# A change to a kernel

A Trainium2 kernel in Tile. Each change is traced through the code before it is run; then its result is given, and at the end why.

## The inputs

From the reference program:

~~~python
D_MODEL = 1024
BATCH = 1
SEQ = 1024
DEPTH = 1
GRID_W = 64
CTX_LEN = 256
N_HEADS_M = 4
D_MLSTM = 1024
HEAD_DIM_M = D_MLSTM // N_HEADS_M
MLSTM_CHUNK = 128
CONV_W = 3
N_GROUPS_S = 4
D_SGU = 1024
GROUP_DIM_S = D_SGU // N_GROUPS_S
SGU_CHUNK = 128
D_FF = 2816
N_MOD = 9
POS_BASE = 10000.0
F_BIAS_LO = 3.0
F_BIAS_HI = 6.0
EPS = 1e-6
PROJ_SIZES = (D_MLSTM, D_MLSTM, D_MLSTM, 4 * N_HEADS_M, D_MLSTM, D_SGU, D_SGU, D_MODEL, D_MODEL)
N_STATE_PIECES = 4
D_PROJ = sum(PROJ_SIZES)
kernel_name = 'hybrid_mlstm_sgu_macaron_block'
_drawn_inputs = setup_inputs
def setup_inputs(seed: int = 0) -> dict:
    key = jax.random.key(seed)
    ks = jax.random.split(key, 28)
    f32 = jnp.float32
    L = DEPTH
    def nrm(k, shape, s):
        return jax.random.normal(k, shape, f32) * s
    def gain(k, shape):
        return 1.0 + 0.05 * jax.random.normal(k, shape, f32)
    i_bias = nrm(ks[10], (L, 2, N_HEADS_M), 0.1)
    f_bias = jnp.linspace(F_BIAS_LO, F_BIAS_HI, N_HEADS_M, dtype=f32) + nrm(ks[11], (L, 2, N_HEADS_M), 0.1)
    return {
        'x': nrm(ks[0], (BATCH, SEQ, D_MODEL), 1.0),
        'c': nrm(ks[1], (BATCH, D_MODEL), 1.0),
        'ctx': nrm(ks[2], (BATCH, CTX_LEN, D_MODEL), 1.0),
        'c_ctx': nrm(ks[3], (D_MODEL,), 1.0),
        'w_ada': nrm(ks[4], (L, D_MODEL, N_MOD * D_MODEL), 0.5 * D_MODEL ** -0.5),
        'b_ada': nrm(ks[5], (L, N_MOD * D_MODEL), 0.01),
        'g_ffn1': gain(ks[6], (L, D_MODEL)),
        'w_ffn1_in': nrm(ks[7], (L, D_MODEL, 2 * D_FF), D_MODEL ** -0.5),
        'w_ffn1_out': nrm(ks[8], (L, D_FF, D_MODEL), D_FF ** -0.5),
        'g_mix': gain(ks[9], (L, D_MODEL)),
        'w_in': nrm(ks[12], (L, D_MODEL, D_PROJ), D_MODEL ** -0.5),
        'b_gates': jnp.stack([i_bias, f_bias], axis=2).reshape(L, 4 * N_HEADS_M),
        'conv_qk_w': nrm(ks[13], (L, CONV_W, 2 * D_MLSTM), CONV_W ** -0.5),
        'conv_qk_b': nrm(ks[14], (L, 2 * D_MLSTM), 0.01),
        'g_head': gain(ks[15], (L, D_MLSTM)),
        'g_sgu': gain(ks[16], (L, D_SGU)),
        'w_s': nrm(ks[17], (L, N_GROUPS_S, SGU_CHUNK, SGU_CHUNK), SGU_CHUNK ** -0.5),
        'b_s': 1.0 + nrm(ks[18], (L, N_GROUPS_S, SGU_CHUNK), 0.1),
        'w_branch_a': nrm(ks[19], (L, D_MLSTM, D_MODEL), D_MLSTM ** -0.5),
        'w_branch_b': nrm(ks[20], (L, D_SGU, D_MODEL), D_SGU ** -0.5),
        'w_out': nrm(ks[21], (L, D_MODEL, D_MODEL), D_MODEL ** -0.5),
        'g_ffn2': gain(ks[22], (L, D_MODEL)),
        'w_ffn2_in': nrm(ks[23], (L, D_MODEL, 2 * D_FF), D_MODEL ** -0.5),
        'w_ffn2_out': nrm(ks[24], (L, D_FF, D_MODEL), D_FF ** -0.5),
        'g_final': gain(ks[25], (D_MODEL,)),
    }
def setup_inputs(seed=0):
    import zlib
    import numpy as np
    out = dict(_drawn_inputs(seed))
    spreads = {}
    factors = {'ctx': 8.0,
     'c_ctx': 6.7,
     'b_ada': 7.727,
     'g_ffn1': 8.0,
     'g_mix': 5.962,
     'conv_qk_w': 63.08,
     'conv_qk_b': 64.0,
     'g_head': 64.0,
     'g_sgu': 8.0,
     'b_s': 6.049,
     'g_ffn2': 8.0}
    for name, (base, spread) in spreads.items():
        noise = np.random.default_rng([zlib.crc32(name.encode()), seed]).standard_normal(out[name].shape)
        drawn = base * np.exp(spread * noise) if base else spread * noise
        out[name] = __import__('jax').numpy.asarray(drawn.astype(out[name].dtype))
    for name, factor in factors.items():
        out[name] = (out[name] * factor).astype(out[name].dtype)
    return out
~~~

## The kernel

This version passes the check below. Parts that the changes do not touch are left out, as marked.

~~~python
from collections import deque
from contextlib import ExitStack
import numpy as np
import concourse.bass as bass
import concourse.tile as tile
from concourse import mybir
F32 = mybir.dt.float32
F32R = mybir.dt.float32r
I32 = mybir.dt.int32
AF = mybir.ActivationFunctionType
ALU = mybir.AluOpType
PSUM = bass.MemoryType.PSUM
DRAM = bass.MemoryType.DRAM
D = 1024
SEQ = 1024
CTX = 256
DFF = 2816
NH = 4
HD = 256
NKT = D // 128
NF = DFF // 128
EPS = 1e-6
BIG = 1e30
NFP = NF // 2
# ... lines 25 to 39 left out
    ctx = ExitStack()
    with ctx:
        _build(ctx, tc, nc, a, out)
def _build(ctx, tc, nc, a, out):
    V, S, G, T = nc.vector, nc.scalar, nc.gpsimd, nc.tensor
    def pool(name, **kw):
        return ctx.enter_context(tc.tile_pool(name=name, bufs=1, reuse_waits="tile", **kw))
# ... lines 47 to 49 left out
    ps = pool("ps", space=PSUM)
    dr = pool("dram", space=DRAM)
    hsp = dr.tile([2, NKT, 128, 512], F32, name="hsp")
# ... lines 53 to 65 left out
    ones = cp.tile([128, 128], F32, name="ones")
# ... lines 67 to 75 left out
    def t2(name, dt=F32, shape=(128, 512)):
        return tp.tile(list(shape), dt, name=name, tag="t2", bufs=12)
    def mm_ps(name):
# ... lines 79 to 110 stand in the diff
    todo = deque()
    def nop():
        pass
    credit = [0]
    def pump(w):
        credit[0] = min(credit[0] + w, 512) if todo else 0
        while todo and credit[0] >= 512:
            f = todo.popleft()
            credit[0] -= COST(f)
            f()
    def flush():
        while todo:
            todo.popleft()()
# ... lines 124 to 131 left out
    def wk(hl, k, w=128, o=0):
        return hl[:, 0, o + k * w:o + (k + 1) * w], hl[:, 1, o + k * w:o + (k + 1) * w]
    def proj(pt, wl, pgs):
        mm3(pt, [wk(wl, k) + (pgs[k][:, 0, :], pgs[k][:, 1, :]) for k in range(NKT)])
    def hnpage(tb, name):
        return hnp.tile([128, 2, 512], F32R, name=name, tag=f"pg{tb}", bufs=8)
    class Norm:
        act = False
        def __init__(self, h, nt, eng, alt=1):
            self.h, self.nt, self.eng, self.alt = h, nt, eng, alt
        def sq(self, d, first=None):
# ... lines 143 to 150 left out
        def sums(self, nj):
            p4 = sm_ps("p4")
            for j in range(nj):
                T.matmul(p4[:, j:j + 1], self.acc[:, j * 128:(j + 1) * 128], ones[:, 0:1], start=True, stop=True)
            return p4
        def rstd(self):
            nj = self.nt // 128
            p4 = self.sums(nj)
            y = rsqrt(p4[:, :nj], nj, 1.0 / D, self.act)
            self.diag = t2("diag")
            for j in range(nj):
                V.tensor_scalar(self.diag[:, j * 128:(j + 1) * 128], ident, y[:, j:j + 1], None, ALU.mult)
        def bcast(self):
            rb = sm_ps("rb")
            T.matmul(rb[:, :self.nt], ones, self.diag[:, :self.nt], start=True, stop=True)
            self.rb = rb[:, :self.nt]
# ... lines 167 to 181 left out
        def queue(self, sc, sh, pages, off=0, gap=(6, 4), cost=512):
            todo.extend([nop] * gap[0] + [self.rstd] + [nop] * gap[1] + [self.bcast])
            for d in range(NKT):
                def f(d=d):
                    pg = pages[d]
                    self.mod(d, sc, sh, pg[:, 0, off:off + self.nt], pg[:, 1, off:off + self.nt])
                f.cost = cost
                todo.append(f)
# ... lines 190 to 193 left out
    class Tail(Norm):
        act = True
        def __init__(self, h, acc, nt):
            super().__init__(h, nt, V)
            self.p4 = sm_ps("p4")
            for j in range(nt // 128):
                T.matmul(self.p4[:, j:j + 1], acc[:, j * 128:(j + 1) * 128], ones[:, 0:1], start=j == 0, stop=False,
                         skip_group_check=True)
        def sq(self, d, last):
            sq = t2("sq")
            S.activation(sq[:, :self.nt], self.h[d], AF.Square)
            for j in range(self.nt // 128):
                T.matmul(self.p4[:, j:j + 1], sq[:, j * 128:(j + 1) * 128], ones[:, 0:1], start=False, stop=last,
# ... lines 207 to 212 stand in the diff
            self.pages = {}
        def put(self, alloc, p, k, src):
            pg = alloc(p)
            split(pg, src)
            self.pages.setdefault(p, {})[k] = pg
        def ready(self, p):
            return len(self.pages.get(p, ())) == 4
        def early(self, alloc, p, k):
            self.put(alloc, p, k, self.lo[k if p == 1 else k + 4])
        def late(self, alloc, half, pairs=False):
            x1, x2, y1, y2 = self.lo[:4], self.lo[4:], self.hi[:4], self.hi[4:]
            def sub(eng, dst, a_, b_):
                return lambda: eng.tensor_tensor(dst, a_, b_, ALU.subtract)
# ... lines 226 to 241 stand in the diff
            return res
# ... lines 243 to 253 stand in the diff
            self.s = {}
            self.u = {}
            self.g = {}
        def fill(self):
            while self.order and self.held < self.depth:
                self.load()
        def half(self, f, i):
            s = self.s.setdefault(f, {})
            if i not in s:
                s[i] = self.raw(f)
                nc.sync.dma_start(s[i], a[self.name][2 * f + i])
            return s[i][:, 0:512], s[i][:, 512:1024]
        def presum(self, f):
# ... lines 267 to 269 left out
            G.tensor_tensor(s1, b1, b2, ALU.add)
            G.tensor_tensor(b1, a1, b1, ALU.subtract)
        def load(self):
            f, p = key = self.order.popleft()
# ... lines 274 to 279 stand in the diff
                s = self.s[f]
                if p in (5, 6) and "s1" not in s:
# ... lines 282 to 290 left out
            self.held += 1
            if p == 3:
                del self.s[f]
        def prod(self, pt, f, p, pages, first):
# ... lines 295 to 311 stand in the diff
                u[bank] = mm_ps("qa") if bank == "A" or bank == "B" and f in self.head else sm_ps("qb")
            pt = u[bank]
            self.prod(pt, f, p, pages, first)
# ... lines 315 to 322 left out
                V.tensor_add(u["y2"], u["p1"], pt)
                V.tensor_add(u["y2"], u["y2"], u["C"])
# ... lines 325 to 329 left out
                V.tensor_mul(u["x1"], u["x1"], u["p1"])
# ... lines 331 to 334 left out
                V.tensor_mul(x2, x2, u["y2"])
                self.out(f, u["x1"], x2, store)
                del self.u[f]
        def out(self, f, lo, hi, store):
# ... lines 339 to 345 left out
            def sub(d, x, y):
                return lambda: V.tensor_tensor(d, x, y, ALU.subtract)
            def st(p, t):
                return lambda: store(p, kp, t)
            for fn in (st(2, lo), sub(lo1, hi1, lo1), st(5, lo1), sub(mid, hi, lo1), sub(hi1, hi, hi1), st(7, hi1),
                       st(6, mid), sub(lo, lo, mid), st(4, lo), st(3, hi)):
                fn.cost = 1152
# ... lines 353 to 360 stand in the diff
            self.ready = deque()
        def fill(self):
            while self.order and len(self.ready) < self.depth:
                self.load()
# ... lines 365 to 369 left out
        def load(self):
# ... lines 371 to 379 left out
            else:
# ... lines 381 to 388 left out
                src = {4: a22, 7: a21, 6: a11, 5: a22, 3: a12}[p]
            w = self.wring()
            split(w, src)
            if p == 4:
                V.tensor_tensor(a22, a22, a21, ALU.add)
# ... lines 394 to 400 stand in the diff
                if grp:
                    pts = [(sm_ps if p in (4, 6) else mm_ps)("po") for _ in range(4)]
                def tile_(pt, kp, m, w, g, cs=slice(0, 512)):
                    sl = slice(m * 128, (m + 1) * 128)
                    for i, (x, y) in enumerate(((0, 0), (0, 1), (1, 0))):
                        T.matmul(pt[:, cs], w[:, x, sl], g[:, y, cs], start=grp and kp == 0 and i == 0,
                                 stop=kp == NFP - 1 and i == 2, skip_group_check=not grp)
# ... lines 408 to 430 stand in the diff
    fx = pool("fx", side="right")
    def fxpage(name, dt=F32R, shape=(128, 2, 512)):
        return fx.tile(list(shape), dt, name=name, tag="fx", bufs=12)
    def fpage(p):
        if p in (1, 2):
# ... lines 436 to 455 stand in the diff
        def head(self):
            s1s = [fxpage("s1s", F32) for _ in range(2)]
            s1v = deque(pg[:, i, :] for pg in s1s for i in range(2))
# ... lines 459 to 464 stand in the diff
                self.q.half(f, i)
                if i:
                    self.q.presum(f)
        def rpage(self, name, shape=(128, 2, 512), dt=F32R):
            return self.rg.tile(list(shape), dt, name=name, tag="ring2", bufs=self.ring2)
        def ring(self):
            i = self.n
            self.n += 1
            if self.rg is None or i % (4 + self.ring2) < 4:
                return xpage("ring", "ring", (128, 2, 512), F32R)
# ... lines 475 to 481 stand in the diff
                nc.sync.dma_start(self.fsp[p][kp], t)
        def gate(self, items, tick=None):
            self.fsp = {p: dr.tile([NFP, 128, 512], F32, name=f"fsp{self.nm}{p}") for p in SEQ if p not in HLP}
            self.hlsp = {p: dr.tile([NFP, 128, 2, 512], F32, name=f"fsp{self.nm}{p}") for p in HLP}
            q, F = self.q, self.F
            q.raw = lambda f: xpage("raw", "rawq")
# ... lines 488 to 494 stand in the diff
                    self.rg = self.c.enter_context(tc.tile_pool(name="rg" + self.nm, bufs=1, side="right", reuse_waits="tile"))
                    self.n = 0
                    q.depth = 4 + self.ring2
                    q.sums = lambda n: self.rg.tile([128, 512], F32, name=n, tag="sums", bufs=2)
                q.step(f, p, F.pages, self.store)
# ... lines 500 to 517 stand in the diff
                n_.act = True
            X, Y = [None] * 4, [None] * 4
            def acc(tb, d, src, sq=None):
                V.scalar_tensor_tensor(hv[tb][d], src, gate[:, d:d + 1], hv[tb][d], ALU.mult, ALU.add)
# ... lines 522 to 582 left out
    def rsqrt(src, n, scale, act=False):
# ... lines 584 to 592 left out
        for _ in range(1 if act else 3):
# ... lines 594 to 600 left out
    mods = cp.tile([128, 9, 2, 8], F32, name="mods")
# ... lines 602 to 651 left out
    QW = 1024 // NQ
    QD = QW // 128
    KP = 512 // QW
    def ada_pages(qt):
        pages = []
        for kp in range(NKT // KP):
            pg = hnp.tile([128, KP, 2, QW], F32, name="adapg", tag=f"pg{1 - qt // 2}", bufs=8)
# ... lines 659 to 672 left out
        pc = sm_ps("adc")
        for i in range(2 * QD):
            T.matmul(pc[:, 2 * i:2 * i + 2], row[:, i * 128:(i + 1) * 128], ident[0:2, 0:2], start=True, stop=True)
        sl = slice(qt * QD, (qt + 1) * QD)
# ... lines 677 to 681 left out
    smod = cp.tile([128, 3, 2, 8], F32, name="smod")
    def scale_mod(i, m, q, g, sl=slice(0, 8)):
        V.scalar_tensor_tensor(smod[:, i, q, sl], mods[:, m, q, sl], 1.0, vs_(g)[:, sl], ALU.add, ALU.mult)
    hgate = cp.tile([128, 2, 2, 8], F32, name="hgate")
    def half_gate(i, m, q):
        V.tensor_scalar(hgate[:, i, q, :], mods[:, m, q, :], 0.5, None, ALU.mult)
# ... lines 688 to 696 stand in the diff
    def load_c(hc):
        for d in range(NKT):
            nc.sync.dma_start(hc[d], a["cT"][d])
    def add_pos(tb, d):
        hv = h[tb][d].rearrange("p (r c) -> p r c", c=64)
# ... lines 702 to 704 left out
            o = 64 + (d - 4) * 64
            pv = pos[:, o:o + 64].unsqueeze(1).to_broadcast([128, 8, 64])
# ... lines 707 to 716 stand in the diff
    hncp = [fxpage("hnc", F32R, (128, 2, 2, 256)) for _ in range(4)]
    hnc = [hncp[d // 2][:, d % 2] for d in range(NKT)]
    nct = Norm(hc, 256, V)
# ... lines 720 to 729 left out
    for qt in range(NQ):
        if qt:
            ada_out(qt, prs[qt])
        for d in range(qt * QD, (qt + 1) * QD):
# ... lines 734 to 780 stand in the diff
        def tile(self, *args, **kw):
            return A.rg.tile(*args, **kw)
    def background():
        yield from ada_steps(adapg1, Rg(), 2, (0, 1))
        for q in range(2):
            half_gate(0, 2, q)
        yield from ada_steps(adapg1, Rg(), 3, (0, 1))
        yield from ada_steps(adapg1, Rg(), 4, (0, 1))
        for q in range(2):
            scale_mod(1, 4, q, "g_mix")
# ... lines 791 to 868 stand in the diff
            flexes.pop()[0].close()
        es = ExitStack()
        flexes.append((es, es.enter_context(tc.tile_pool(name=name, bufs=1, side="right", reuse_waits="tile"))))
    def fl(tag, name, shape, dt, bufs):
        return flexes[-1][1].tile(list(shape), dt, name=name, tag=tag, bufs=bufs)
# ... lines 874 to 876 left out
        up = False
    class Stream:
        def __init__(self):
            self.q, self.ready, self.extra, self.n = deque(), deque(), 0, 0
# ... lines 881 to 898 left out
        def run(self, n, hook=None):
            for i in range(n):
                if not self.ready:
                    self.fill()
                run, hl = self.ready.popleft()
                run(hl)
                self.fill()
                if hook is not None:
                    hook(i)
# ... lines 908 to 912 left out
    st = Stream()
# ... lines 914 to 919 left out
        def __init__(self, name, emit, early):
            self.name, self.emit = name, emit
            self.r = {}
            self.bar = Bar()
            for i in range(4, 8) if early else ():
                self.get(i, raw2)
# ... lines 926 to 983 left out
    class Pair:
        def __init__(self, name, i, emit, ctx_emit=None):
            self.name, self.i, self.emit, self.ctx_emit = name, i, emit, ctx_emit
            self.steps = PSEQ if ctx_emit is None else PSEQ[:1] + (8,) + PSEQ[1:]
# ... lines 988 to 1001 left out
        def prod(self, p, hl):
# ... lines 1003 to 1044 left out
            elif p == 6:
                V.tensor_add(self.x, self.x, pt)
                emit(self.i, 1, 0, self.x, self.B)
# ... lines 1048 to 1054 stand in the diff
            for k in range(4):
                st.q.append((lambda p=p, k=k: r.load(p, k), lambda hl, p=p, k=k: r.prod(p, k, hl)))
# ... lines 1057 to 1066 stand in the diff
        for p in pr.steps:
            st.q.append((lambda p=p: pr.load(p), lambda hl, p=p: pr.prod(p, hl)))
        return len(pr.steps)
    def plus(dst, x, pt, func=AF.Copy):
# ... lines 1071 to 1075 left out
                S.activation(dst, dst, func)
    def emit_v(half, j, m, x, pt):
# ... lines 1078 to 1084 stand in the diff
                def run(hl, k=k, j=j):
                    for i in range(2):
                        if k == 0:
                            cv[i, j] = sm_ps("pvc")
                        for n, (x, y) in enumerate(THREE):
                            T.matmul(cv[i, j], hnc[k][:, x, i * 128:(i + 1) * 128], hl[:, y, :], start=k == 0 and n == 0,
                                     stop=k == NKT - 1 and n == 2)
                        pump(512)
                        if k == NKT - 1:
# ... lines 1094 to 1100 stand in the diff
        S.activation(dst, pre, AF.Identity, bias=vc("conv_b", ct), scale=w[1])
        V.scalar_tensor_tensor(dst[:, 1:n], pre[:, 0:n - 1], w[0], dst[:, 1:n], ALU.mult, ALU.add)
        V.scalar_tensor_tensor(dst[:, 0:n - 1], pre[:, 1:n], w[2], dst[:, 0:n - 1], ALU.mult, ALU.add)
# ... lines 1104 to 1124 left out
    def emit_sig(dram):
        def emit(i, j, half, x, pt):
            t = t2("sg")
            plus(t, x, pt, AF.Sigmoid)
# ... lines 1129 to 1141 stand in the diff
    nc.sync.dma_start(bgB, a["b_gates"].partition_broadcast(128))
    V.tensor_add(sel, ident[0:32, 0:16], ident[0:32, 16:32])
    wgr = t2("wgr", shape=(128, 8, 16))
    nc.sync.dma_start(wgr, a["wg"].rearrange("p (k c) -> p k c", k=8))
# ... lines 1146 to 1153 stand in the diff
        pg_ = mm_ps("pgr")
        if n == 2:
            terms = [(k, hnc[k]) for k in range(NKT)]
# ... lines 1157 to 1162 left out
        for j, (k, pg) in enumerate(terms):
# ... lines 1164 to 1172 left out
        pt = sm_ps("pgt")
# ... lines 1174 to 1184 left out
        S.activation(e, e, AF.Exp, scale=-1.0)
        S.activation(e, e, AF.Ln, bias=ones[:, 0:1])
# ... lines 1187 to 1239 left out
        pc = sm_ps("pc")
# ... lines 1241 to 1284 left out
    for _ in range(24):
        slow(next, gm, None, cost=1536)
    st.run(nk + nq)
    flush()
    for _ in gm:
# ... lines 1290 to 1295 left out
        wv = fl("wv", "wv", (128, 257), F32, 3)
# ... lines 1297 to 1307 left out
    def context(h_):
# ... lines 1309 to 1312 left out
        pt = sm_ps("ptc")
# ... lines 1314 to 1320 left out
        for s_ in range(2):
# ... lines 1322 to 1324 left out
            yield
        for d in range(2):
            nc.sync.dma_start(csp[h_, d].rearrange("p (c x) -> p c x", c=2), C[d])
    def contexts():
# ... lines 1329 to 1334 stand in the diff
            return fl(tag, name, shape, dt, bufs)
    def background2():
        for m_ in (5, 6, 7, 8):
            yield from ada_steps(lambda: fl("adapg", "adapg", (128, 512), F32, 3), Fx(), m_, (0,))
# ... lines 1339 to 1348 left out
        for _ in g_:
# ... lines 1350 to 1389 left out
    barvs.up = True
# ... lines 1391 to 1402 left out
        raw, banks = {}, {}
        def load(dt, kh):
            if dt not in raw:
                raw[dt] = rawpg("rawt")
                nc.sync.dma_start(raw[dt], a[name][dt])
            t = raw[dt][:, kh * 512:(kh + 1) * 512]
            if kh:
                del raw[dt]
            return t
# ... lines 1412 to 1414 left out
                    banks[dt, tb] = mm_ps("pt")
# ... lines 1416 to 1424 left out
        for dt, kh, tbs in order:
# ... lines 1426 to 1442 left out
        def __init__(self, h_):
            self.h = h_
            self.P, self.iB = {}, {}
# ... lines 1446 to 1619 left out
    for tb in range(2):
# ... lines 1621 to 1623 left out
    for tb in range(2):
# ... lines 1625 to 1629 left out
    for n_ in n3:
        n_.act = True
# ... lines 1632 to 1635 left out
        hv = h2[tb][dt]
# ... lines 1637 to 1639 left out
    for tb in range(2):
        tiles("w_o", [(dt, kh, (tb,)) for dt in range(NKT) for kh in range(2)], mixp, fin_o)
    for tb in range(2):
# ... lines 1643 to 1652 left out
    def put(n_, tb, d, pool_, cs=slice(0, 512)):
        o_ = n_.h[d]
        if pool_:
            G.tensor_tensor(o_, o_, n_.rs, ALU.mult)
        else:
            V.scalar_tensor_tensor(o_, o_, vc("g_final", d), n_.rb, ALU.mult, ALU.mult)
        nc.sync.dma_start(out[d, :, tb * 512 + cs.start:tb * 512 + cs.stop], o_)
    def bc(n_):
        n_.bcast()
        n_.rs = t2("rbs")[:, :n_.nt]
# ... lines 1663 to 1684 left out
    x, c, ctx, c_ctx = A(x)[0], A(c)[0], A(ctx)[0], A(c_ctx)
# ... lines 1686 to 1694 left out
    parts = {
        "b_ada": _cols(A(b_ada)[0]), "g_ffn1": _cols(A(g_ffn1)[0]), "g_mix": _cols(A(g_mix)[0]),
        "g_ffn2": _cols(A(g_ffn2)[0]), "g_final": _cols(A(g_final)), "g_head": _cols(A(g_head)[0]),
        "g_sgu": _cols(A(g_sgu)[0]), "c": _cols(c), "c_ctx": _cols(c_ctx),
        "conv_w": np.concatenate([_cols(A(conv_qk_w)[0, j]) for j in range(3)], axis=1),
        "conv_b": _cols(A(conv_qk_b)[0]),
# ... lines 1701 to 1737 left out
def kernel(**inputs):
# ... lines 1739 to 1743 left out
    for name, v in arrs.items():
        arrays[f"in_{name}_dram"] = v
        args[name] = nc.dram_tensor(f"in_{name}_dram", v.shape, mybir.dt.from_np(v.dtype), kind="ExternalInput").ap()
# ... lines 1747 to 1752 left out
~~~

## The check

Each version is built for the chip and then run in the instruction-level simulator with its race detector on. The run must end, and the outputs must be finite and agree with the reference within bounds. A version can fail by a data race, a semaphore race, a deadlock, NaN or inf, wrong values, a read of memory that it has not written, or a refusal by the build. The simulator fills memory that was never written with NaN and refuses most reads of bytes that still belong to an earlier tile. Tile gives a tile its slot at its first write; tiles of one tag take their slots in the order in which the code first writes them, while other ready work may be reordered; a deadlock over slots is found when the kernel is built. The race detector takes semaphore waits and drains, with what follows from them, as order. Queue order serves between TensorE's matmuls and transposes, except in the row-tile case below; on another engine it does not order a compute instruction's write after an earlier compute instruction's read, whatever the distance. It also counts as data races, when nothing orders them, two engines on one PSUM bank and 32-partition quadrant, reads included; two matmuls from different row tiles of one tiling mode into one bank and quadrant; and two Pool instructions in which different Q7 cores both read or both write the same 16 partitions, the cores being counted from each operand's start partition. A wait on an engine's compute instruction covers its earlier compute instructions. Most reads of SBUF or PSUM bytes last written under another tensor's name are refused, padding included.

## Change 1, to the kernel above

~~~diff
--- before.py
+++ after.py
@@ -79,32 +79,6 @@
         return ps.tile([128, 512], F32, name=name, tag="mm", bufs=4)
     def sm_ps(name):
         return ps.tile([128, 512], F32, name=name, tag="sm", bufs=4)
-    class Weights:
-        def __init__(self, order, name):
-            self.c = ExitStack()
-            self.pool = self.c.enter_context(tc.tile_pool(name=name, bufs=1, reuse_waits="tile"))
-            self.order = deque(order)
-            self.ready = deque()
-            self.held = 0
-        def load(self):
-            n, i, w = self.order.popleft()
-            src = a[n][i]
-            raw = self.pool.tile([128, w], F32, name="raw", tag="raw", bufs=2)
-            nc.sync.dma_start(raw, src)
-            hl = self.pool.tile([128, 2, w], F32R, name="hl", tag="hl", bufs=3)
-            split(hl, raw)
-            self.ready.append((n, i, hl))
-            self.held += 1
-        def take(self, n, i):
-            if not self.ready:
-                self.load()
-            n_, i_, hl = self.ready.popleft()
-            assert (n, i) == (n_, i_)
-            return hl
-        def done(self, n=1):
-            self.held -= n
-            while self.order and self.held < 3:
-                self.load()
     def split(hl, src):
         S.copy(hl[:, 0, :], src)
         V.tensor_sub(hl[:, 1, :], src, hl[:, 0, :].bitcast(F32))
@@ -207,6 +181,17 @@
                          skip_group_check=True)
         def sums(self, nj):
             return self.p4
+    class Pn(Norm):
+        def sq(self, d):
+            if d == 0:
+                self.p4 = sm_ps("p4")
+            sq = t2("sq")
+            S.activation(sq[:, :self.nt], self.h[d], AF.Square)
+            for j in range(self.nt // 128):
+                T.matmul(self.p4[:, j:j + 1], sq[:, j * 128:(j + 1) * 128], ones[:, 0:1], start=d + j == 0, stop=d == NKT - 1,
+                         skip_group_check=True)
+        def sums(self, nj):
+            return self.p4
     class Factors:
         def __init__(self, lo, hi):
             self.lo, self.hi = lo, hi
@@ -226,16 +211,21 @@
             def put(p, k, src):
                 return lambda: self.put(alloc, p, k, src)
             res = []
+            if pairs:
+                for k in range(4):
+                    res += half(k) + half(k + 4) + [sub(V, x1[k], y1[k], x1[k]), put(5, k, x1[k]),
+                                                    sub(V, y1[k], y2[k], y1[k]), put(7, k, y1[k])]
+                for k in range(4):
+                    res += [sub(V, x1[k], y2[k], x1[k]), put(6, k, x1[k])]
+                for k in (1, 2, 3, 0):
+                    res += [sub(V, x2[k], x2[k], x1[k]), put(4, k, x2[k]), put(3, k, y2[k])]
+                return res
             for k in range(4):
                 res += half(k) + [sub(V, x1[k], y1[k], x1[k]), put(5, k, x1[k])]
             for k in range(4):
                 res += half(k + 4) + [sub(V, x1[k], y2[k], x1[k]), put(6, k, x1[k])]
             for k in range(4):
                 res += [sub(V, y1[k], y2[k], y1[k]), put(7, k, y1[k])]
-            if pairs:
-                for k in (1, 2, 3, 0):
-                    res += [sub(V, x2[k], x2[k], x1[k]), put(4, k, x2[k]), put(3, k, y2[k])]
-                return res
             for k in range(4):
                 res += [sub(V, x2[k], x2[k], x1[k]), put(4, k, x2[k])]
             res += [put(3, k, y2[k]) for k in range(4)]
@@ -243,11 +233,14 @@
     SEQ = (1, 6, 5, 7, 2, 4, 3)
     HSEQ = (1, 2, 5, 6, 7, 4, 3)
     class Gate:
-        def __init__(self, name, raw, ring, depth, sums, pairs, head):
+        def __init__(self, name, raw, ring, depth, sums, pairs, head, alone=None, ctx=None):
             self.name, self.raw, self.ring, self.depth, self.sums, self.pairs = name, raw, ring, depth, sums, pairs
             fs = [f for kp in range(pairs) for f in (kp, kp + pairs)]
             self.head = fs[:head]
-            self.steps = [(f, p) for p in HSEQ for f in self.head] + [(f, p) for f in fs[head:] for p in SEQ]
+            self.ctx, self.K = ctx, {}
+            self.alone = fs if alone is None else fs[:alone]
+            self.steps = [(f, p) for p in HSEQ for f in self.head] + [
+                (f, p) for f in fs[head:] for p in (SEQ if f in self.alone else SEQ[:1] + (8,) + SEQ[1:])]
             self.order = deque(self.steps)
             self.ready = deque()
             self.held = 0
@@ -274,6 +267,8 @@
             if p in (1, 2):
                 src = self.half(f, 0)[p - 1]
                 self.half(f, 1)
+            elif p == 8:
+                src = self.half(f, 1)[0]
             else:
                 a1, a2 = self.half(f, 0)
                 b1, b2 = self.half(f, 1)
@@ -295,17 +290,26 @@
             key, hl = self.ready.popleft()
             assert key == (f, p)
             i = 0
-            for k in range(4):
+            for k in range(4 if p != 8 else 0):
                 sl = slice(k * 128, (k + 1) * 128)
                 for x, y in ((0, 0), (0, 1), (1, 0)):
                     T.matmul(pt, hl[:, x, sl], pages[p][k][:, y, :], start=first and i == 0, stop=i == 11,
                              skip_group_check=not first)
                     i += 1
                 pump(512)
+            if f not in self.alone and p in (1, 2, 8, 4):
+                if p == 1:
+                    self.K[f] = mm_ps("pk")
+                ctx_mm(self.K[f], hl, 0 if p in (1, 2) else 1, 0 if p in (1, 8) else 1)
+                if p == 4:
+                    ctx_out(f, self.K.pop(f))
             self.held -= 1
             self.fill()
         def step(self, f, p, pages, store):
             u = self.u.setdefault(f, {})
+            if p == 8:
+                self.prod(None, f, p, pages, False)
+                return
             bank = {1: "A", 2: "A", 6: "B", 7: "B", 4: "B", 5: "C", 3: "C"}[p]
             first = p in (1, 6, 5)
             if first:
@@ -353,8 +357,9 @@
                 todo.append(fn)
     OSEQ = (1, 2, 4, 7, 6, 5, 3)
     class Out:
-        def __init__(self, name, raw, fsp, hlsp, graw, wring, gring, depth):
+        def __init__(self, name, raw, fsp, hlsp, graw, wring, gring, depth, ctx=None):
             self.name, self.raw, self.fsp, self.hlsp = name, raw, fsp, hlsp
+            self.ctx = ctx
             self.graw, self.wring, self.gring, self.depth = graw, wring, gring, depth
             self.order = deque((p, kp) for p in OSEQ for kp in range(NFP))
             self.rw = {}
@@ -394,7 +399,8 @@
             if p not in self.hlsp:
                 gr, g = g, self.gring()
                 split(g, gr)
-            self.ready.append((p, kp, w, g))
+            gc = self.ctx[0](kp if p == 1 else kp + NFP) if self.ctx is not None and p in (1, 2) else None
+            self.ready.append((p, kp, w, g, gc))
         def run(self, post, post3, last, tick, halves=1):
             for p in OSEQ:
                 grp = p not in (2, 3)
@@ -408,23 +414,48 @@
                     pump(512 // halves)
                 group = self.depth if p == 3 else 0
                 for kp in range(NFP - group):
-                    p_, kp_, w, g = self.ready.popleft()
+                    p_, kp_, w, g, gc = self.ready.popleft()
                     assert (p, kp) == (p_, kp_)
                     for m, pt in enumerate(pts):
                         tile_(pt, kp, m, w, g)
+                    if gc is not None:
+                        if p == 1 and kp == 0:
+                            cps = [sm_ps("pc") for _ in range(2)]
+                        rows_mm(cps, w, gc, p == 1 and kp == 0, p == 2 and kp == NFP - 1)
+                        if p == 2 and kp == NFP - 1:
+                            self.ctx[1](cps)
                     self.fill()
                     if tick is not None and p not in (4, 7):
                         tick()
                 for hx in range(halves if p == 3 else 0):
                     cs = slice(hx * 512 // halves, (hx + 1) * 512 // halves)
                     for m, pt in enumerate(pts):
-                        for p_, kp_, w, g in list(self.ready)[:group]:
+                        for p_, kp_, w, g, _ in list(self.ready)[:group]:
                             assert p_ == p
                             tile_(pt, kp_, m, w, g, cs)
                         post3(m, pt, hx, cs)
                 if p != 3:
                     post(p, pts)
             last()
+    def rows_mm(cps, w, gc, first, last):
+        for m in range(4):
+            for i, (x, y) in enumerate(((0, 0), (0, 1), (1, 0))):
+                T.matmul(cps[m // 2][:, (m % 2) * 256:(m % 2 + 1) * 256], w[:, x, m * 128:(m + 1) * 128], gc[:, y, :],
+                         start=first and m % 2 == 0 and i == 0, stop=last and i == 2, skip_group_check=True)
+            pump(256)
+    def ctx_mm(pt, hl, j, kh):
+        for k in range(4):
+            for i, (x, y) in enumerate(((0, 0), (0, 1), (1, 0))):
+                T.matmul(pt[:, j * 256:(j + 1) * 256], hl[:, x, k * 128:(k + 1) * 128], hnc[kh * 4 + k][:, y, :],
+                         start=j + kh + k + i == 0, stop=kh == 1 and k == 3 and i == 2, skip_group_check=True)
+            pump(256)
+    def ctx_out(f, pt):
+        sil = t2("sil")[:, :256]
+        S.activation(sil, pt[:, 0:256], AF.Silu)
+        V.tensor_mul(sil, sil, pt[:, 256:512])
+        g = t2("gc", F32R, (128, 2, 256))
+        split(g, sil)
+        nc.sync.dma_start(gcsp[f // 2, :, f % 2], g.bitcast(F32))
     HLP = (3, 5, 6)
     HEAD = 3
     warm = cp.tile([128, 1], F32, name="warm")
@@ -436,20 +467,26 @@
             return hnpage(0, "fa")
         return hnpage(1, "fb") if p in (5, 6) else fxpage("fc")
     xps = []
+    xps.append(pool("x"))
     def xpage(tag, name, shape=(128, 1024), dt=F32):
-        if not xps:
-            xps.append(pool("x"))
         return xps[0].tile(list(shape), dt, name=name, tag=tag, bufs=4)
     def rawpg(name="rawq"):
         return xpage("raw", name)
     def ringpg(name="ring"):
         return xpage("ring", name, (128, 2, 512), F32R)
     class Stage:
-        def __init__(self, nm, w_in, ring2):
+        def __init__(self, nm, w_in, ring2, parts=False):
             self.nm, self.ring2, self.rg, self.n = nm, ring2, None, 0
-            self.c, self.ch = ExitStack(), ExitStack()
+            self.c, self.ch, self.cl = ExitStack(), ExitStack(), ExitStack()
+            self.parts, self.nh = parts, 1 if parts else 2
             hp = self.ch.enter_context(tc.tile_pool(name="h" + nm, bufs=1, side="right", reuse_waits="tile"))
-            self.h = [[hp.tile([128, 512], F32, name="h", tag="h", bufs=16) for _ in range(NKT)] for _ in range(2)]
+            if parts:
+                self.hl = self.cl.enter_context(tc.tile_pool(name="hl" + nm, bufs=1, reuse_waits="tile"))
+                pgs = [self.hl.tile([128, 2, 512], F32, name="h", tag="a", bufs=4) for _ in range(4)]
+                self.h = [[pgs[d][:, tb, :] if d < 4 else hp.tile([128, 512], F32, name="h", tag="h", bufs=8)
+                           for d in range(NKT)] for tb in range(2)]
+            else:
+                self.h = [[hp.tile([128, 512], F32, name="h", tag="h", bufs=16) for _ in range(NKT)] for _ in range(2)]
             self.F = Factors(*self.h)
             self.w_in = w_in
             self.q = None
@@ -459,6 +496,8 @@
             self.q = Gate(self.w_in, lambda f: fxpage("rawh", F32, (128, 1024)), self.ring, 4,
                           lambda n: s1v.popleft(), NFP, HEAD)
             self.heads = [(f, i) for i in (0, 1) for f in self.q.head]
+        def fpage(self, p):
+            return self.hl.tile([128, 2, 512], F32R, name="fc", tag="a", bufs=4) if self.parts and p == 3 else fpage(p)
         def preload(self):
             if self.heads:
                 f, i = self.heads.pop(0)
@@ -475,7 +514,7 @@
             return self.rpage("ring")
         def store(self, p, kp, t):
             if p in HLP:
-                pg = self.rg.tile([128, 2, 512], F32R, name="fhl", tag="sums_h", bufs=2)
+                pg = self.rg.tile([128, 2, 512], F32R, name="fhl", tag="sums_h", bufs=self.nh)
                 split(pg, t)
                 nc.sync.dma_start(self.hlsp[p][kp], pg.bitcast(F32))
             else:
@@ -488,7 +527,7 @@
             q.fill()
             todo.extend(items)
             for n, (f, p) in enumerate(q.steps):
-                while not F.ready(p):
+                while p != 8 and not F.ready(p):
                     todo.popleft()()
                 if p == 3 and self.rg is None:
                     self.ch.close()
@@ -500,18 +539,24 @@
                 if tick is not None and self.rg is not None and n % 4 == 0:
                     tick()
             flush()
+        def outpool(self):
+            self.cl.close()
+            self.cl = ExitStack()
+            self.ogp = self.cl.enter_context(tc.tile_pool(name="og" + self.nm, bufs=1, reuse_waits="tile"))
+        def og(self, name, shape=(128, 1024), dt=F32):
+            return self.ogp.tile(list(shape), dt, name=name, tag="og", bufs=4)
         def rawpage(self, f):
             if f < 4 or 12 <= f < 16:
                 return hnp.tile([128, 1024], F32, name="rw", tag="pg0", bufs=8)
             if f < 12:
                 return hnp.tile([128, 1024], F32, name="rw", tag="pg1", bufs=8)
             return fxpage("rw", F32, (128, 1024))
-        def outp(self, name, graw, gring, gate, nlo, lo_rows, final, keep, tick=None, halves=1, first=None):
+        def outp(self, name, graw, gring, gate, nlo, lo_rows, final, keep, tick=None, halves=1, first=None, ctx=None):
             o = Out(name, self.rawpage, self.fsp, self.hlsp, graw,
-                    lambda: xpage("ring", "wring", (128, 2, 512), F32R), gring, 4)
+                    lambda: xpage("ring", "wring", (128, 2, 512), F32R), gring, 4, ctx)
             o.fill()
-            h3 = [self.rg.tile([128, 1024], F32, name="h3", tag="sums_h", bufs=2) if d % 4 == 0 else
-                  fxpage("h3", F32, (128, 1024)) for d in range(NKT)]
+            h3 = [(self.og("h3") if self.parts else self.rg.tile([128, 1024], F32, name="h3", tag="sums_h", bufs=2))
+                  if d % 4 == 0 else fxpage("h3", F32, (128, 1024)) for d in range(NKT)]
             hv = [[h3[d][:, tb * 512:(tb + 1) * 512] for d in range(NKT)] for tb in range(2)]
             nj = [Norm(hv[tb], 512, V) for tb in range(2)]
             for n_ in nj:
@@ -688,9 +733,26 @@
     def it(f, *args):
         return lambda: f(*args)
     gcsp = dr.tile([NFP, 128, 2, 2, 256], F32, name="gcsp")
-    W = Weights([("w1i", f, 1024) for f in range(2 * NF)], "w1")
-    A = Stage("1", "w1i", 3)
+    COVER = 11
+    A = Stage("1", "w1i", 0, True)
     h = A.h
+    A.q = Gate("w1i", lambda f: rawpg(), A.ring, 4, lambda n: t2(n), NFP, 2, COVER)
+    cover = deque((f, j, kh) for f in A.q.alone for j in range(2) for kh in range(2))
+    cready = deque()
+    craw = {}
+    cring = [0]
+    def cload():
+        f, j, kh = cover.popleft()
+        if kh == 0:
+            craw[f, j] = rawpg("rawc")
+            nc.sync.dma_start(craw[f, j], a["w1i"][2 * f + j])
+        cring[0] += 1
+        hl = ringpg("hl") if (cring[0] - 1) % 12 < 4 else hnpage(1, "hl")
+        split(hl, craw[f, j][:, kh * 512:(kh + 1) * 512])
+        cready.append((f, j, kh, hl))
+    def cfill(n):
+        while cover and len(cready) < n:
+            cload()
     hcp = [fxpage("hc", F32, (128, 4, 256)) for _ in range(2)]
     hc = [hcp[d // 4][:, d % 4, :] for d in range(NKT)]
     pos = fxpage("pos", F32, (128, 320))
@@ -707,10 +769,9 @@
         V.tensor_tensor(hv, hv, pv, ALU.add)
     load_c(hc)
     apg = [ada_pages(0), ada_pages(1)]
-    W.load()
-    W.load()
+    cfill(2)
     apg.append(ada_pages(2))
-    W.load()
+    cfill(4)
     apg.append(ada_pages(3))
     nc.sync.dma_start(cst[:, 1:], a["cst"].rearrange("p (a b) -> p a b", a=5)[:, 1:])
     nc.sync.dma_start(pos, a["pos"])
@@ -734,47 +795,39 @@
             mod0(d)
         if qt == 0:
             prs.append(ada_mm(apg[3]))
-    n1 = [Norm(h[tb], 512, V) for tb in range(2)]
+    n1 = [Pn(h[tb], 512, V) for tb in range(2)]
     s0, b0 = smod[:, 0, 0, :], mods[:, 0, 0, :]
     def slow(fn, *args, cost=1024):
         f = it(fn, *args)
         f.cost = cost
         todo.append(f)
-    for f in range(NF):
-        if f < NKT:
-            for tb in range(2):
-                nc.sync.dma_start(h[tb][f], a["xT"][f, :, tb * 512:(tb + 1) * 512])
-        if 2 <= f < 2 + NKT:
-            for tb in range(2):
-                slow(add_pos, tb, f - 2)
-                slow(n1[tb].sq, f - 2)
-                slow(nc.sync.dma_start, hsp[tb, f - 2], h[tb][f - 2], cost=0)
-        if f == 2 + NKT:
-            todo.extend([n1[0].rstd, nop, n1[1].rstd, nop, n1[0].bcast, n1[1].bcast])
+    def stats(tb):
+        for d in range(NKT):
+            slow(add_pos, tb, d, cost=640)
+            slow(n1[tb].sq, d, cost=0)
+            slow(nc.sync.dma_start, hsp[tb, d], h[tb][d], cost=0)
+        todo.extend([nop, n1[tb].rstd, nop, nop, n1[tb].bcast])
+    for i, f in enumerate(A.q.alone):
+        if i < 4:
+            for d in range(4):
+                d += 4 * (i % 2)
+                nc.sync.dma_start(h[i // 2][d], a["xT"][d, :, (i // 2) * 512:(i // 2 + 1) * 512])
+        if i == 1:
+            stats(0)
             for d in range(NKT):
-                slow(n1[0].inplace, d, s0, b0)
-                slow(A.F.early, fpage, 1 if d < 4 else 2, d % 4)
-            for d in range(NKT):
-                slow(n1[1].inplace, d, s0, b0)
-        if f == 12:
-            A.head()
-        if f > 12:
-            A.preload()
-        wa = W.take("w1i", 2 * f)
-        wb = W.take("w1i", 2 * f + 1)
-        pa, pb = mm_ps("pa")[:, :256], mm_ps("pb")[:, :256]
-        proj(pa, wa, hnc)
-        W.done()
-        proj(pb, wb, hnc)
-        W.done()
-        sil = t2("sil")[:, :256]
-        S.activation(sil, pa, AF.Silu)
-        V.tensor_mul(sil, sil, pb)
-        g = t2("gc", F32R, (128, 2, 256))
-        split(g, sil)
-        nc.sync.dma_start(gcsp[f // 2, :, f % 2], g.bitcast(F32))
-    flush()
-    W.c.close()
+                slow(n1[0].inplace, d, s0, b0, cost=640)
+                slow(A.F.early, A.fpage, 1 if d < 4 else 2, d % 4, cost=640)
+            stats(1)
+        if i == COVER - 1:
+            A.q.fill()
+        bank = mm_ps("pk")
+        for j in range(2):
+            for kh in range(2):
+                f_, j_, kh_, hl = cready.popleft()
+                assert (f, j, kh) == (f_, j_, kh_)
+                ctx_mm(bank, hl, j, kh)
+                cfill(10)
+        ctx_out(f, bank)
     def adapg1():
         return A.rg.tile([128, 512], F32, name="adapg", tag="adapg", bufs=2)
     class Rg:
@@ -791,78 +844,93 @@
     bg = background()
     def tick():
         next(bg, None)
-    A.gate(A.F.late(fpage, lambda k: []), tick)
+    A.gate(A.F.late(A.fpage, lambda k: [it(n1[1].inplace, k, s0, b0)]), tick)
+    A.outpool()
     s1_, b1_ = smod[:, 1, 0, :], mods[:, 3, 0, :]
     FM = Factors(None, None)
     wready, raws = deque(), deque()
     def wload(f):
-        if f < 2:
-            raw = [t2("rawc") for _ in range(2)]
-            for i in range(2):
-                nc.sync.dma_start(raw[i], a["w1o"][f][:, i * 512:(i + 1) * 512])
-        else:
+        if f < 3:
+            raws.append(t2("rawc"))
+            nc.sync.dma_start(raws[-1], a["w1o"][f][:, 512:1024])
+        elif f % 2:
+            n = min(2, NF - f)
             pg = rawpg("rawc")
-            nc.sync.dma_start(pg, a["w1o"][f])
-            raw = [pg[:, i * 512:(i + 1) * 512] for i in range(2)]
-        raws.append(raw)
+            nc.sync.dma_start(pg[:, 0:n * 512].rearrange("p (n c) -> p n c", n=n),
+                              a["w1o"][f:f + n, :, 512:1024].rearrange("n p c -> p n c"))
+            raws.extend(pg[:, i * 512:(i + 1) * 512] for i in range(n))
     crn = [0]
-    def cring():
+    def wring():
         crn[0] += 1
-        return A.rpage("wring") if (crn[0] - 1) % 7 < 3 else ringpg("wring")
+        return A.og("wring", (128, 2, 512), F32R) if (crn[0] - 1) % 6 < 2 else ringpg("wring")
+    def gpage(f, tag="sums"):
+        g = A.rg.tile([128, 2, 256], F32R, name="gc", tag=tag, bufs=2)
+        nc.sync.dma_start(g.bitcast(F32), gcsp[f // 2, :, f % 2])
+        return g
     def wsplit(f):
-        g = A.rg.tile([128, 2, 256], F32R, name="gc", tag=("sums", "adapg")[f % 2], bufs=2)
-        nc.sync.dma_start(g.bitcast(F32), gcsp[f // 2, :, f % 2])
-        raw = raws.popleft()
-        hl = []
+        g = gpage(f, ("sums", "adapg")[f % 2])
+        hl = wring()
+        split(hl, raws.popleft())
+        wready.append((hl, g))
+    hcsp = dr.tile([8, 128, 256], F32, name="hcsp")
+    def ctx_rows(cps, d, hv):
+        V.scalar_tensor_tensor(hv, cps[d // 2 % 2][:, (d % 2) * 256:(d % 2 + 1) * 256], hgate[:, 0, 1, d:d + 1], hv,
+                               ALU.mult, ALU.add)
+    def ctx_lo(cps):
         for i in range(2):
-            hl.append(cring())
-            split(hl[-1], raw[i])
-        wready.append((hl, g))
+            t = t2("hc", F32, (128, 2, 256))
+            for j in range(2):
+                nc.sync.dma_start(t[:, j, :], a["cT"][2 * i + j])
+            for j in range(2):
+                ctx_rows(cps, 2 * i + j, t[:, j, :])
+                nc.sync.dma_start(hcsp[2 * i + j], t[:, j, :])
     def low(n_, d):
         FM.lo = n_.h
-        if d in (3, 4):
+        if d in (3, 4, 5):
             wload(d - 3)
-        elif d == 5:
-            wsplit(0)
+        if d in (5, 6):
+            wsplit(d - 5)
         n_.inplace(d, s1_, b1_)
         FM.early(fpage, 1 if d < 4 else 2, d % 4)
     def fin1(n_):
         FM.hi = n_.h
         todo.extend([nop, n_.rstd, nop, nop, nop, n_.bcast])
         for fn in FM.late(fpage, lambda k: [it(n_.inplace, k, s1_, b1_)], True):
-            slow(fn, cost=832)
-    A.outp("w1o", lambda: A.rpage("graw", (128, 512), F32), lambda: xpage("raw", "gring", (128, 2, 512), F32R),
+            slow(fn)
+    grn = [0]
+    def graw():
+        grn[0] += 1
+        if grn[0] % 3 == 0:
+            return A.rg.tile([128, 512], F32, name="graw", tag="sums_h", bufs=1)
+        return A.og("graw", (128, 512))
+    A.outp("w1o", graw, lambda: xpage("raw", "gring", (128, 2, 512), F32R),
            hgate[:, 0, 0, :], lambda n_: n_.bcast(), low, fin1,
-           lambda tb, d, t: nc.sync.dma_start(hsp[tb, d], t), tick)
+           lambda tb, d, t: nc.sync.dma_start(hsp[tb, d], t), tick, ctx=(gpage, ctx_lo))
     for _ in bg:
         pass
     hcp = [t2("hc", F32, (128, 2, 256)) for _ in range(4)]
     hc = [hcp[d // 2][:, d % 2, :] for d in range(NKT)]
-    load_c(hc)
-    pcs = [mm_ps("pc") for _ in range(4)]
-    wload(2)
-    wsplit(1)
+    for d in range(4, NKT):
+        nc.sync.dma_start(hc[d], a["cT"][d])
+    pcs = [sm_ps("pc") for _ in range(2)]
     for f in range(NF):
         hl, g = wready.popleft()
-        for d in range(NKT):
-            sl = slice((d % 4) * 128, (d % 4 + 1) * 128)
-            pt = pcs[d // 2][:, (d % 2) * 256:(d % 2 + 1) * 256]
-            for i, (x, y) in enumerate(((0, 0), (0, 1), (1, 0))):
-                T.matmul(pt, hl[d // 4][:, x, sl], g[:, y, :], start=f == 0 and d % 2 == 0 and i == 0,
-                         stop=f == NF - 1 and i == 2, skip_group_check=True)
-            pump(256)
+        rows_mm(pcs, hl, g, f == 0, f == NF - 1)
         if f + 3 < NF:
             wload(f + 3)
         if f + 2 < NF:
             wsplit(f + 2)
-    flush()
     A.c.close()
     nct = Norm(hc, 256, V)
     nct.act = True
-    for d in range(NKT):
-        V.scalar_tensor_tensor(hc[d], pcs[d // 2][:, (d % 2) * 256:(d % 2 + 1) * 256], hgate[:, 0, 1, d:d + 1], hc[d],
-                               ALU.mult, ALU.add)
+    for d in range(4):
+        nc.sync.dma_start(hc[d], hcsp[d])
         nct.sq(d)
+    for d in range(4, NKT):
+        ctx_rows(pcs, d, hc[d])
+        nct.sq(d)
+        nc.sync.dma_start(hcsp[d], hc[d])
+    nct.rstd()
     flexes = []
     def flex(name):
         if flexes:
@@ -1048,7 +1116,7 @@
                 emit(self.i, 1, 1, self.y, self.x)
             elif p == 3:
                 emit(self.i, 0, 1, self.x, pt)
-    def rows_steps(name, emit, side=(), early=False):
+    def rows_steps(name, emit, early=False):
         r = Rows(name, emit, early)
         n = 0
         for p in RSEQ:
@@ -1057,10 +1125,6 @@
                 n += 1
                 if n == 4:
                     st.q.append(r.bar)
-            if p == 2:
-                for load, run in side:
-                    st.q.append((lambda load=load: load(r), run))
-                    n += 1
         return n, r.bar
     def pair_steps(*args):
         pr = Pair(*args)
@@ -1078,7 +1142,7 @@
         t = t2("vo")
         plus(t, x, pt)
         nc.sync.dma_start(vsp[half * 4 + m, :, j * 512:(j + 1) * 512], t)
-    cv = {}
+    cv, cvr = {}, {}
     def ctxv():
         for k in range(NKT):
             for j in range(2):
@@ -1094,7 +1158,12 @@
                             t = t2("vo")
                             S.copy(t, cv[i, j])
                             nc.sync.dma_start(vcsp[i, :, j * 512:(j + 1) * 512], t)
-                yield (lambda r, k=k, j=j: r.r[k][:, j * 512:(j + 1) * 512]), run
+                def load(k=k, j=j):
+                    if j == 0:
+                        cvr[k] = rawpg("rawv")
+                        nc.sync.dma_start(cvr[k], a["wv"][k])
+                    return cvr[k][:, j * 512:(j + 1) * 512]
+                yield load, run
     def conv3(dst, pre, ct, n):
         o = VEC["conv_w"][0]
         w = [vec[:, o + j * 16 + ct:o + j * 16 + ct + 1] for j in range(3)]
@@ -1129,13 +1198,41 @@
             nc.sync.dma_start(dram[half, i + j], t)
         return emit
     flex("m1")
-    nv, barv = rows_steps("wv", emit_v, ctxv(), True)
-    hnc = [fl("hnc", "hnc", (128, 2, 256), F32R, 8) for _ in range(NKT)]
-    nct.queue(smod[:, 1, 1, :], mods[:, 3, 1, :], hnc, gap=(1, 2), cost=1280)
+    nv, barv = rows_steps("wv", emit_v, True)
+    ncv = 0
+    for step in ctxv():
+        st.q.append(step)
+        ncv += 1
     nk = sum(pair_steps("wk", i, emit_kq(ksp, 8), emit_kc) for i in range(0, NKT, 2))
     nq = sum(pair_steps("wq", i, emit_kq(qsp, 0)) for i in range(0, NKT, 2))
     ns = sum(pair_steps(n, i, emit_sig(d_)) for n, d_ in (("wo", osp), ("wga", gasp), ("wgb", gbsp))
              for i in range(0, NKT, 2))
+    barv.up = True
+    st.run(20)
+    flush()
+    A.cl.close()
+    hncc = ExitStack()
+    hncl = hncc.enter_context(tc.tile_pool(name="hnc", bufs=1, reuse_waits="tile"))
+    hnc = [hncl.tile([128, 2, 256], F32R, name="hnc", tag="hnc", bufs=8) for _ in range(NKT)]
+    def hc_load(i):
+        t = hncl.tile([128, 2, 256], F32, name="hcl", tag="hcl", bufs=1)
+        nc.sync.dma_start(t, hcsp[2 * i:2 * i + 2].rearrange("n p c -> p n c"))
+        for j in range(2):
+            nct.h[2 * i + j] = t[:, j, :]
+    def hc_mod(d):
+        nct.mod(d, smod[:, 1, 1, :], mods[:, 3, 1, :], hnc[d][:, 0, :], hnc[d][:, 1, :])
+    def hc_bcast():
+        nct.bcast()
+        t = t2("rbs")[:, :256]
+        S.copy(t, nct.rb)
+        nct.rb = t
+    todo.append(hc_bcast)
+    for d in range(NKT):
+        if d % 2 == 0:
+            slow(hc_load, d // 2, cost=0)
+        slow(hc_mod, d, cost=1280)
+    st.run(nv - 20)
+    flush()
     gpg = t2("gpg")
     GN = gpg[:, 0:160].rearrange("p (i c) -> p i c", i=10)
     bgB, sel = gpg[:, 160:176], gpg[0:32, 176:192]
@@ -1146,8 +1243,7 @@
     wgp = t2("wgp", F32R, (128, 8, 32))
     S.copy(wgp[:, :, 0:16], wgr)
     V.tensor_sub(wgp[:, :, 16:32], wgr, wgp[:, :, 0:16].bitcast(F32))
-    barv.up = True
-    st.run(nv)
+    st.run(ncv)
     grow = []
     for n in range(3):
         w = 256 if n == 2 else 512
@@ -1329,6 +1425,7 @@
         for h_ in range(NH):
             yield from context(h_)
             yield
+    hncc.close()
     flex("m2")
     class Fx:
         def tile(self, shape, dt, name, tag, bufs):
~~~

### Trace

1. The hunks in order:
 - `Weights` goes, and `Pn` arrives (sums of squares in one `sm` bank).
 - `Factors.late` gets a new order for `pairs`.
 - `Gate` gains `alone`, step 8 and a context bank `K` (tag `mm`).
 - `Out` carries `gc` pages and two `sm` banks `cps`.
 - `rows_mm`, `ctx_mm` and `ctx_out` are new, and the `x` pool opens early.
 - `Stage` with `parts` has left pool `hl` (4 x 4 KiB) and right pool `h` (8 x 2 KiB), later pool `og`, and `sums_h` with one slot.
 - The front loop covers 11 blocks through `ringpg`/`hnpage`.
 - The tail handles only the upper columns, with `hcsp` in DRAM, and its `flush()` is gone.
 - The value stage runs 20 steps before `hncl` opens, and `ctxv` loads its own raws.

2. `Pn`: for 512 tokens, j=0..3. `start=d + j == 0` is true once and clears the bank's bits. Columns 1 to 3 then meet clear bits and overwrite at d=0; d=1..7 add. By the Trainium skill's PSUM page, several column groups may share one such start. `rstd` reads `self.p4` after the last write. It holds.

3. Are all 22 context blocks computed, each once? `fs` is 0,11,1,12,...,10,21. `alone` is the first 11 (0,11,1,12,2,13,3,14,4,15,5), done in the front loop. The other 11 take the sequence 1,8,6,5,7,2,4,3. Their `ctx_mm` calls have (j,kh) = (0,0) at 1, (1,0) at 8, (0,1) at 2, (1,1) at 4. The start falls at p=1, k=0, i=0, and both halves stop at kh=1, k=3. `ctx_out` writes `gcsp[f // 2, :, f % 2]` for every f.

4. Is the step 8 source still raw? `src = self.half(f, 1)[0]` is b1. `G.tensor_tensor(b1, a1, b1, ALU.subtract)` overwrites b1 only in `presum`, reached from p in (5,6), loaded after 8; Tile orders that write after the split's read. The p=4 source line is left out. The activation for 4 is a difference while 3 takes plain `y2`, which agrees with a plain b2 weight at 4.

5. Front loop slots. There are 44 `hl` tiles, of which numbers 0..3 modulo 12 go to `ring` and the other eight to `pg1`. First trip: four ring tiles are ready, and `cfill(10)` then goes on into `pg1`, whose eight `ada` pages feed matmuls already issued. Last trip, i=10: numbers 40..43 (4..7 modulo 12) lie in `pg1`, so the four ring slots that `A.q.fill()` takes need only tiles of earlier trips. Heads 0 and 11 take four `raw` pages, exactly the tag.

6. Is `h` loaded before its reads? `stats(0)` is queued at i=1, after the DMAs of `h[0]` at i=0 and 1. `stats(1)` sits behind 5120+2560+10240 = 17920 of credit. A trip gives 16 x 256 = 4096, so it starts around i=5, and `h[1]` was issued at i=2 and 3. The queue totals 25600 against 40960 available, so pages 1 and 2 exist before the gate.

7. Fx pages in the gate: pages 7 and 4 take 8 and `hncp` takes 4, total 12. Page 3 goes to `hl`, tag `a`, four slots. These held `h[.][0..3]`; their last reader is `sub(V, x2[k], x2[k], x1[k])`, emitted before any `put(3, ...)`. No later instruction has to free a slot. The right `h` pool closes only at p=3, after `F.ready(3)`.

8. PSUM in the gate: the heads use A and B, four `mm`, after the last `pk` is read. Later blocks need K and A in `mm`, B and C in `sm`. Step 8 returns before choosing a bank, and `range(4 if p != 8 else 0)` keeps `pt=None` out of matmuls. The banks used inside `ada_steps` are on left-out lines.

9. Could `gpage` with two `sums` slots deadlock under depth 4? `fill` prepares kp=0..3. The DMA for kp=2 waits for kp=0's `rows_mm`. That matmul and the `tile_` matmuls before it need only kp=0's w, g and gc, all issued earlier, and free banks evacuated by earlier ScalarE and VectorE work. The raw DMA for kp=3 may queue behind it, yet kp=0 does not need kp=3. The cycle does not close.

10. `cps`: p=1 uses four `mm`, and `cps` two `sm`. `start` is `first and m % 2 == 0 and i == 0`, once per bank; the odd m finds clear bits. p=1 takes blocks kp and p=2 blocks kp+11, low columns, hence d=0..3. `ctx_lo` reads both banks before p=4 asks for four `sm`. It reads `hgate[:, 0, 1, ...]`, written by `background`. Gate steps are now 14+63+88=165, ticking from n=12 to 164, 39 times, plus 21 in `outp` up to there. The yields of `ada_steps` are left out, so this is not proved, though the gate alone ticks more than before (34).

11. `og`, four slots: `graw` pages are freed by their split in the same load, and `h3[0]` and `h3[4]` stay. The first two `wring` tiles take the other two; numbers 2..5 go to `ring`, and number 6 waits for number 0's matmuls, already issued. Raws: `wload(0..2)` one each, then 3,5,...,19 two each and 21 one, 22 in all. `wsplit(2)` at f=0 finds one.

12. Fx in the tail: `h3` has 6, page 7 takes 4, leaving 2. For k=1 pages 4 and 3 take 2, freeing `h3[1]` and `h3[5]`; k=2 and 3 likewise. k=0, whose source is in `og`, uses the last freed pair. The order (1,2,3,0) fits 12 slots.

13. The missing `flush()`: which pools do queued items still touch? `A.c.close()` closes `rg`. Pending items use `h3` (fx, `og`), `hnp` and fx pages; `og` closes only after `st.run(20); flush()`. Are the pages there when `Rows.prod` asks? About 44 items at 1024 need roughly 45000, and the tail gives 22528, enough through about k=2 of pages 5 and 7. Pages 1 and 2 exist for the likely first eight steps. `RSEQ` and the pumps there are left out.

14. Context norm: `ctx_rows(pcs, d, ...)` indexes `d // 2 % 2`: 4,5 to bank 0, 6,7 to bank 1. Rows 0..3 return from `hcsp` after `ctx_lo` wrote them, all eight are squared, and `hcsp[4..7]` is stored before `hc_load` reads. `S.copy(t, nct.rb)` frees the bank before `pvc` takes four `sm`. `hcl` with one slot waits on mods issued earlier. `barv.up` precedes the run, and `hnc` is complete by `flush()` before `ctxv` and the gate rows.

15. Space: `hncl` is 16+2 KiB on the left, while `m1` loses 16 KiB. The total cannot be formed. `hncc.close()` comes before `m2`, and no printed left pool lies above it.

16. No step reached a fault. The riskiest new access is the run of 20 steps with late pages still queued, supported by the credit count and closed for memory by `flush()` before `A.cl.close()`; next is the two-slot `sums` page, closed by issue order. The forecast is a pass, with a remainder for left-out lines.

Verdict before the run: it passes the check (chance of passing: 77 in 100).

### Result

The version passed the check.

## Why change 1 passed

A near version deadlocked:

~~~text
DeadlockException: Deadlock detected!
Tile ring_8615 (needed by I-8616, InstTensorCopy from kernel.py::83) is waiting for a slot of tag 'ring' (without tag= or offset=, a tile's tag is its name) of pool 'x' (bufs=4); all of that tag's slots are held by ring_8506, ring_8522, ring_8538, ring_8574.
Tile pr_8592 (needed by I-8611, InstMatmult from kernel.py::1024) is waiting for a slot of tag 'sm' of pool 'ps' (bufs=4); all of that tag's slots are held by pr_8589, pr_8590, pr_8591, rb_8596.
Tile rawv_8849 (needed by I-8850, InstDMACopy from kernel.py::1164) is waiting for a slot of tag 'raw' of pool 'x' (bufs=4); all of that tag's slots are held by rawv_8723, rawv_8759, rawv_8807, rawv_8829.
[cut]
~~~

From that version to this one:

~~~diff
--- before.py
+++ after.py
@@ -1222,5 +1222,10 @@
     def hc_mod(d):
         nct.mod(d, smod[:, 1, 1, :], mods[:, 3, 1, :], hnc[d][:, 0, :], hnc[d][:, 1, :])
-    todo.append(nct.bcast)
+    def hc_bcast():
+        nct.bcast()
+        t = t2("rbs")[:, :256]
+        S.copy(t, nct.rb)
+        nct.rb = t
+    todo.append(hc_bcast)
     for d in range(NKT):
         if d % 2 == 0:
~~~

The easiest place to break was the context norm's broadcast bank. `bcast` puts `rb` into a slot of tag `sm`, which has four. The eight `hc_mod` calls that read it are queued at `cost=1280` and spread through `st.run(nv - 20)`, whose products need `sm` banks themselves.

In the near version, `todo.append(nct.bcast)` left the mods reading PSUM. The message shows `rb_8596` beside three `pr` tiles, with `pr_8592` waiting for a slot for I-8611. `ring_8615` also waits, at a copy whose source line is likely `S.copy(hl[:, 0, :], src)` in `split`. Likely the `ring` holders are freed only by matmuls behind I-8611, while the mods that would free `rb` come after that stalled work. The message names waiters and holders, not every edge.

`hc_bcast` breaks this: `S.copy(t, nct.rb)` moves the row to a `t2` slot directly after the matmul, and `nct.rb = t` sends all eight mods to SBUF. The bank then depends on one copy that needs no `ring` page. The deciding rule, a tile waits until one of its tag's slots is free, comes from the message.

On a chip. No chip run of this version is shown, and a pass in the simulator leaves that open.

The trace in hindsight. The forecast was right. Step 14 decided it, by naming `S.copy(t, nct.rb)` as what frees the bank. It tied this to `pvc`, which does use `sm`, but the near run stopped earlier in effect: the waiter was `pr_8592`. Step 16 then ranked the 20-step run and the two-slot `sums` page as the riskiest, and left out the bank that actually broke nearby. 

The pass settles the doubts left open in steps 8, 10, 13 and 15: the banks inside `ada_steps`, whether `hgate` is written before `ctx_lo`, whether pages exist for the first 20 steps, and the space total. Steps 4, 8, 10 and 13 rested on left-out lines, and the queue sums in steps 6 and 13 on the unprinted `COST`.

To carry over. When a broadcast in a shared PSUM tag is read by queued, spaced-out work, count that tag's slots against the products running in between, and, if they do not suffice, see that the bank is released before they need it, as here by a prompt copy to SBUF.
